# A change to a kernel

A Trainium2 kernel in raw Bass. Each change is traced through the code before it is run; then its result is given, and at the end why.

## The inputs

From the reference program:

~~~python
D_MODEL = 1024
BATCH = 1
SEQ = 512
DEPTH = 2
DEC_BATCH = 8
DEC_SEQ = 4
PAST_LEN = 1024
PAGE_SIZE = 128
HEAD_DIM = 64
A_HEADS = D_MODEL // 128
A_WIDTH = A_HEADS * HEAD_DIM
A_LORA_W = 64
A_LORA_A = 64
A_SHIFT = 3 * A_WIDTH + A_LORA_W + A_LORA_A
A_GN_EPS = 64e-5
B_HEADS = D_MODEL // 128
B_WIDTH = B_HEADS * HEAD_DIM
B_BIAS_INIT = -6.0
C_WINDOWS = (128, 512, 2048)
C_DILATIONS = (1, 4, 16)
C_GROUPS = 3
C_HEADS = (3 * D_MODEL) // 512
C_WIDTH = C_HEADS * HEAD_DIM
C_QKV = C_GROUPS * C_WIDTH
ROPE_THETA = 10000.0
NORM_EPS = 1e-6
Q_BLOCK = 128
IN_SIZES = (A_SHIFT, A_WIDTH, 3 * B_WIDTH, B_WIDTH, 3 * C_QKV, C_WIDTH, 3 * D_MODEL)
D_IN = A_SHIFT + A_WIDTH + 3 * B_WIDTH + B_WIDTH + 3 * C_QKV + C_WIDTH + 3 * D_MODEL
kernel_name = 'hybrid_rwkv7_stickbreak_dilated_step'
~~~

The reference program's inputs, by name, type and shape:

~~~text
x_prompt: float32 [1, 512, 1024]
x_sample: float32 [8, 4, 1024]
state_a_wkv: float32 [2, 8, 8, 64, 64]
state_a_shift: float32 [2, 8, 1664]
cache_b_k: float32 [2, 80, 128, 8, 64]
cache_b_v: float32 [2, 80, 128, 8, 64]
cache_c1_kv: float32 [2, 8, 128, 2, 6, 64]
cache_c2_kv: float32 [2, 8, 512, 2, 6, 64]
cache_c3_kv: float32 [2, 8, 1024, 2, 6, 64]
page_table: int32 [8, 8]
norm_w: float32 [2, 1024]
w_in: float32 [2, 1024, 11136]
a_mu: float32 [2, 1664]
a_w0: float32 [2, 512]
a_w2: float32 [2, 64, 512]
a_a0: float32 [2, 512]
a_a2: float32 [2, 64, 512]
a_kk: float32 [2, 512]
a_ka: float32 [2, 512]
a_rk: float32 [2, 8, 64]
a_gn_w: float32 [2, 512]
a_gn_b: float32 [2, 512]
b_bias: float32 [2, 8]
c_qnorm: float32 [2, 64]
c_knorm: float32 [2, 64]
w_br_a: float32 [2, 512, 1024]
w_br_b: float32 [2, 512, 1024]
w_br_c: float32 [2, 384, 1024]
w_out: float32 [2, 1024, 1024]
~~~

## The kernel

This version passes the check below. Parts that the changes do not touch are left out, as marked.

~~~python
import itertools
from contextlib import ExitStack
import numpy as np
import concourse.bass as bass
from concourse import mybir
F32 = mybir.dt.float32
F32R = mybir.dt.float32r
I32 = mybir.dt.int32
ALU = mybir.AluOpType
ACT = mybir.ActivationFunctionType
AX_X = mybir.AxisListType.X
P = 128
# ... lines 13 to 15 left out
A_HEADS, B_HEADS, C_HEADS, C_GROUPS = 8, 8, 6, 3
# ... lines 17 to 23 left out
NT = SEQ + NDEC
# ... lines 25 to 58 left out
C_UNITS = [(g, p, which) for g in range(C_GROUPS - 1) for p in range(3) for which in range(3)]
C_UNITS += [(C_GROUPS - 1, p, which) for p in range(3) for which in range(2)] + [(C_GROUPS - 1, p, 2) for p in range(3)]
plan("gate_a", [("w_in", ZA0 + j * P, P, KT) for j in range(4)])
plan("proj_c", [("w_in", (CQ0, CK0, CV0)[which] + g * C_WIDTH + p * P, P, KT) for g, p, which in C_UNITS])
# ... lines 63 to 155 left out
def build(nc, I, O):
    ctx = ExitStack()
    with ctx:
        uid = [0]
        def sb(name, shape, dt=F32, c=ctx):
            uid[0] += 1
            return c.enter_context(nc.sbuf_tensor(f"{name}_{uid[0]}", shape, dt))
# ... lines 163 to 198 left out
        def store(eng, dst, src, stored=None):
            stores[0] += stored is None
            eng.dma_start(dst, src).then_inc(out_stored if stored is None else stored, 16)
# ... lines 202 to 222 left out
        L = {k: v[l] for k, v in I.items() if len(v.shape) > 1 and v.shape[0] == DEPTH and k not in CONST_W and k != "resident"}
# ... lines 224 to 379 left out
        def keep_cache(sp, i, batches=range(DEC_BATCH)):
            for b in batches:
                src, dst = L[f"cache_c{i + 1}_kv"][b], O[f"c{i + 1}_kv_sample"][l][b]
                stay = dst.shape[0] - DEC_SEQ
                flat = lambda x: x.rearrange("r k h d -> (r k h d)").rearrange("(s x) -> s x", s=16)
                sp.dma_start(flat(dst[0:stay]), flat(src[src.shape[0] - stay:])).then_inc(copies_done, 16)
# ... lines 386 to 388 left out
        e.I, e.O, e.L, e.l, e.K = I, O, L, l, K
        e.sb, e.sem, e.ps, e.ident, e.x_split = sb, sem, ps, ident, x_split
# ... lines 391 to 406 left out
def stage_norm(nc, c, e):
# ... lines 408 to 419 left out
    with nc.Block() as block:
        @block.sync
        def _(sp):
            sp.wait_ge(e.sample_first, 16)
            sp.dma_start(sample[:, :], e.y_rows[TT]).then_inc(sample_in, 16)
            for name, (a, b) in PRM.items():
                src = e.L[name]
                src = src.rearrange("h d -> (h d)") if len(src.shape) == 2 else src
                sp.dma_start(rows[a:b, :], src.rearrange("(r c) -> r c", c=P)).then_inc(prm_in, 16)
# ... lines 429 to 462 left out
        def _(v):
# ... lines 464 to 467 left out
            def scale(i):
# ... lines 469 to 480 left out
            for i in range(8):
                if i < 5:
                    mean(i)
                if 1 <= i < 6:
                    scale(i - 1)
# ... lines 486 to 503 left out
def stage_rwkv(nc, c, e):
# ... lines 505 to 511 left out
    def halves(x):
        return x.rearrange("p (h t) -> p h t", h=2)
# ... lines 514 to 527 left out
    c2 = ExitStack()
# ... lines 529 to 543 left out
    with nc.Block() as block:
# ... lines 545 to 552 left out
        def _(pe):
# ... lines 554 to 558 left out
            def lora(j):
# ... lines 560 to 564 left out
                for which in range(2):
                    u = 2 * j + which
                    if u >= 2:
                        pe.wait_ge(sig_done, u - 1)
                    R = slice(64 * which, 64 * which + 64)
# ... lines 570 to 602 left out
        def _(a):
# ... lines 604 to 606 left out
            for s, j in enumerate(A_TILES):
                o = e.unit_wait(a)
                a.activation(halves(pa[:, j]), o[:, :, 0:HALF], ACT.Identity, scale=ommu[:, j:j + 1])
# ... lines 610 to 616 left out
                if 2 <= s < 6:
# ... lines 618 to 621 left out
                    a.activation(b3[:, n], k_[:, n], ACT.Identity, scale=column("a_kk", n))
                    a.activation(B0[:, n], k_[:, n], ACT.Square, scale=column("a_kk", n)).then_inc(kk_sq, 1)
                if 4 <= s < 8:
                    n = s - 4
                    for which, (dst, pn) in enumerate(((B1, "a_w0"), (b2, "a_a0"))):
                        u = 2 * n + which
                        a.wait_ge(lora_mm, u + 1)
                        a.activation(halves(dst[:, n]), spare(u), ACT.Sigmoid, bias=column(pn, n)).then_inc(sig_done, 1)
                    a.wait_ge(sig_done, 2 * n + 2)
                    a.activation(B4[:, n], b2[:, n], ACT.Identity, scale=column("a_ka", n), bias=omka[:, n:n + 1]).then_inc(k_factor, 1)
# ... lines 632 to 635 left out
        def _(v):
# ... lines 637 to 654 left out
            for s, j in enumerate(A_TILES):
# ... lines 656 to 671 left out
                if s == 10:
                    for n in range(4):
                        v.wait_ge(kk_mm, n + 2)
                        i = v.tensor_tensor(halves(b3[:, n]), spare(n + 1), halves(b3[:, n]), ALU.mult)
# ... lines 676 to 689 left out
    c2 = ExitStack()
# ... lines 691 to 696 left out
    with nc.Block() as block:
# ... lines 698 to 705 left out
        def _(pe):
# ... lines 707 to 733 left out
            for ck in range(NCHUNK):
                u, q, t = 5 + ck, ck % 2, slice(ck * CHUNK, (ck + 1) * CHUNK)
                pe.wait_ge(tr_taken, u - 1)
                for j in range(4):
                    for src, at_half in ((k_, q), (b2, 1 - q)):
                        i = pe.matmul(ps[64 * at_half:64 * at_half + 64, u % 2, j * P:(j + 1) * P], src[:, j, t], e.ident[:, :],
# ... lines 740 to 751 left out
        def _(a):
            a.activation(E1, B1, ACT.Exp, scale=-DECAY_RATE).then_inc(e1, 1)
            a.activation(E2, B4, ACT.Exp, scale=DECAY_RATE).then_inc(e2, 1)
            a.wait_ge(e2, 1)
            a.activation(B4, B4, ACT.Exp, scale=-DECAY_RATE).then_inc(e3, 1)
# ... lines 757 to 773 left out
        def _(v):
# ... lines 775 to 793 left out
            for kind, src in enumerate((b2, k_)):
                v.tensor_tensor(keys_s[:, kind].rearrange("p j (b t) -> p j b t", t=4), src[:, :, SEQ:NT].rearrange("p j (b t) -> p j b t", t=4),
                                pc[:, :, 8:16].unsqueeze(3).to_broadcast([P, 4, 8, 4]), ALU.mult).then_inc(be_done, 1)
            for j in range(4):
                v.wait_ge(rk_mm, j + 1)
                v.tensor_tensor(halves(e.yb[:, j]), spare(j), halves(v_[:, j]), ALU.mult).then_inc(bonus_done, 1)
# ... lines 800 to 805 left out
    c2 = ExitStack()
    NF = 4
    W = 4 * CHUNK
    S = [[e.sb(f"inv{f}_{n}", [P, 2 * W if n == "y" and f == 8 % NF else W], c=c2) for n in ("x", "xt", "lt", "mt", "y", "lm")]
         for f in range(NF)]
# ... lines 811 to 976 left out
def _rwkv_sequence(nc, c, e, pa, b2, b3, T, pc):
# ... lines 978 to 981 left out
    c2 = ExitStack()
# ... lines 983 to 1011 left out
    with nc.Block() as block:
# ... lines 1013 to 1025 left out
        def _(pe):
            def scores(ck):
# ... lines 1028 to 1030 left out
                for p, hh in HEADS:
                    for src, half in ((kap, q), (b2, 1 - q)):
                        last = pe.matmul(ps[rows(half), AT_BANK + hh, p * CHUNK:(p + 1) * CHUNK], src[rows(hh), p, t], rho[rows(hh), p, t],
                                         start=True, stop=True)
                last.then_inc(at_mm, 1)
            def sample_scores():
                for p, hh in HEADS:
                    for kind, src in enumerate((b2, kap)):
                        row = 64 * hh + 32 * kind
                        last = pe.matmul(ps[row:row + 32, X_BANK, p * NDEC:(p + 1) * NDEC], src[rows(hh), p, SEQ:NT], rho[rows(hh), p, SEQ:NT],
# ... lines 1041 to 1132 left out
        def _(a):
# ... lines 1134 to 1147 left out
            for kind, src in enumerate((g1, rho)):
                for to in range(2):
                    for hh in range(2):
                        i = a.copy(dg[rows(to), :, 2 * kind + hh, :], src[rows(hh), 0:4, SEQ:NT])
# ... lines 1152 to 1238 left out
def stage_stick_breaking(nc, c, e):
# ... lines 1240 to 1274 left out
    c2 = ExitStack()
# ... lines 1276 to 1285 left out
    halves = lambda x: x.rearrange("p (h t) -> p h t", h=2)
    with nc.Block() as block:
# ... lines 1288 to 1360 left out
        def _(v):
            split.weights_lo(v, 0)
            split.weights_lo(v, 1)
            def centre(j):
                v.wait_ge(mean_mm, j + 1)
                v.scalar_tensor_tensor(halves(ya[:, j]), pair(j), -1.0 / HD, halves(ya[:, j]), ALU.mult, ALU.add).then_inc(centred, 1)
            def scale(n):
# ... lines 1368 to 1370 left out
                v.scalar_tensor_tensor(halves(ya[:, j]), pair(n + 1), e.prm[:, w:w + 1], halves(ya[:, j]), ALU.mult,
                                       ALU.mult).then_inc(scaled, 1)
            for s in range(8):
# ... lines 1374 to 1385 left out
                if s in (5, 6):
                    scale(2 * (s - 5))
                    scale(2 * (s - 5) + 1)
# ... lines 1389 to 1401 left out
    c2 = ExitStack()
# ... lines 1403 to 1415 left out
    with nc.Block() as block:
# ... lines 1417 to 1495 left out
        def _(a):
# ... lines 1497 to 1504 left out
            def logs(h, part):
# ... lines 1506 to 1511 left out
                a.activation(b0, b0, ACT.Exp, scale=-1.0).then_inc(exp_done[part], 1)
# ... lines 1513 to 1573 left out
    c2 = ExitStack()
# ... lines 1575 to 1628 left out
    with nc.Block() as block:
# ... lines 1630 to 1642 left out
        def _(pe):
            def turn(i, blocks):
                if i >= NT_BANKS:
                    pe.wait_ge((takeA, takeD)[(i - NT_BANKS) % 2], (i - NT_BANKS) // 2 + 1)
                for j, (src, m) in enumerate(blocks):
                    last = pe.transpose(ps[0:m, T_BANK + i % NT_BANKS, j * P:(j + 1) * P], src, e.ident[:, :])
# ... lines 1649 to 1652 left out
            def turn_keys(ch):
                slot_full(pe, ch)
                for j in range(4):
                    turn(4 * ch + j, [(slot(ch)[:, j, p * P:(p + 1) * P], P) for p in range(4)])
            def turn_weights(half):
# ... lines 1658 to 1660 left out
                for r in range(2):
                    turn(i0 + r, [(w[:, (4 * r + j) * P:(4 * r + j + 1) * P], P) for j in range(4)])
                turn(i0 + 2, [(w[:, PAST_LEN:NK], NDEC)])
# ... lines 1664 to 1714 left out
        def _(a):
            A = e.cA
            def logs_of(half, step):
# ... lines 1718 to 1721 left out
                elif step == 1:
                    A(a, a.activation(s[:, :], s[:, :], ACT.Exp, scale=-1.0))
# ... lines 1724 to 1750 left out
            take(a, a.copy, NKR + 2, takeA)
            for step in range(3):
                logs_of(1, step)
            gate_silus(VALUES[0], VALUES[0] + 3)
            weights_of(1)
            gate_silus(VALUES[0] + 3, VALUES[0] + 2 + TURN_AFTER_VALUES)
            take(a, a.copy, NKR + 4, takeA)
            gate_silus(VALUES[0] + 2 + TURN_AFTER_VALUES, VALUES[1] + 2 + OWN_AFTER_VALUES)
            sample_out(0)
            gate_silus(VALUES[1] + 2 + OWN_AFTER_VALUES, VALUES[1] + 1 + N_PAGES)
            sample_out(1)
        @block.vector
        def _(v):
            D = e.cD
            D(v, v.tensor_tensor(own[:, 0:8], e.bias_b[:, :], K["rowhead"][:, :], ALU.mult))
            D(v, v.tensor_reduce(rowbias[:, :], own[:, 0:8], AX_X, ALU.add))
            D(v, v.memset(ones[:, :], 1.0))
            def scores_of(half):
                z = zb[half]
                v.wait_ge(z_mm, 8 * (half + 1))
                v.tensor_scalar(z[:, 0:PAST_LEN], ps[:, Z_BANK:Z_BANK + 2, :].rearrange("p a b -> p (a b)"), rowbias[:, 0:1], None, ALU.add)
                D(v, v.tensor_scalar(z[:, PAST_LEN:NK], ps[:, NEW_BANK, NDEC * half:NDEC * (half + 1)], rowbias[:, 0:1], None, ALU.add))
                v.sem_inc(z_done, 1)
            def rests_of(half, step):
                z, s = zb[half], sp_[half]
                new = slice(32 * half, 32 * half + 32)
                if step == 0:
                    v.wait_ge(ln_done, half + 1)
                    D(v, v.scalar_tensor_tensor(s[:, :], z[:, :], 0.0, s[:, :], ALU.max, ALU.add))
                    D(v, v.tensor_tensor(s[:, PAST_LEN:NK], s[:, PAST_LEN:NK], K["bnew"][:, new], ALU.mult))
                elif step == 1:
                    D(v, v.tensor_tensor_scan(s[:, ::-1], ones[:, :].to_broadcast([P, NK]), s[:, ::-1], 0.0, ALU.mult, ALU.add))
                else:
                    D(v, v.tensor_tensor(z[:, :], z[:, :], s[:, :], ALU.subtract))
                    v.tensor_tensor(z[:, PAST_LEN:NK], z[:, PAST_LEN:NK], K["bnewneg"][:, new], ALU.add).then_inc(r_done, 1)
            def gate_branches(first, last):
                for place in range(first, last):
                    for f in tiles.ends(place):
                        gate_branch(v, f)
            def own_rows(half):
                v.wait_ge(y_mm, N_PAGES * (half + 1))
                if half:
                    v.wait_ge(f_mm, 1)
                v.tensor_tensor(own[:, :].rearrange("p (h d) -> p h d", d=HD), ps[:, Y_BANK[half], :].rearrange("p (h d) -> p h d", d=HD),
                                K["rowhead"][:, :].unsqueeze(2).to_broadcast([P, 8, HD]), ALU.mult).then_inc(own_done, 1)
            RESTS_AFTER = (4 * 12 + 1, 4 * 12 + 3, 4 * 13 + 3)
            split.weights_lo(v, 0)
            gate_branches(0, 1)
            for i in range(1, NKR, 2):
                if i == 5:
                    split.weights_lo(v, 1)
                if i % 4 == 1 and i >= 8:
                    gate_branches(i // 4 - 1, i // 4)
                take(v, v.tensor_copy, i, takeD)
                if i == 4 * 9 + 1:
                    scores_of(0)
                if i in RESTS_AFTER:
                    rests_of(0, RESTS_AFTER.index(i))
            scores_of(1)
            take(v, v.tensor_copy, NKR + 1, takeD)
            gate_branches(NCH - 1, NCH + 1)
            for step in range(3):
                rests_of(1, step)
            gate_branches(VALUES[0], VALUES[0] + 2 + TURN_AFTER_VALUES)
            take(v, v.tensor_copy, NKR + 3, takeD)
            take(v, v.tensor_copy, NKR + 5, takeD)
            gate_branches(VALUES[0] + 2 + TURN_AFTER_VALUES, VALUES[1])
            own_rows(0)
            gate_branches(VALUES[1], VALUES[1] + 1 + N_PAGES)
            own_rows(1)
    c2.close()
def stage_windows(nc, c, e):
    yc = e.yc = e.sb("yc", [P, 3, NT])
    ps, K = e.ps, e.K
    G, CH = C_GROUPS, C_HEADS
    kTn, qTn = [e.sb(n, [P, G * 3, NDEC], c=c) for n in ("ck_new_t", "cq_new_t")]
    vn = e.sb("cv_new", [NDEC, G, C_WIDTH], c=c)
    c1 = ExitStack()
    qT, kT = e.sb("cq", [P, G * 3, NT], c=c1), e.sb("ck", [P, G * 3, NT], c=c1)
    cv = e.sb("cv", [P, G, 5, C_WIDTH], c=c1)
# ... lines 1831 to 1838 stand in the diff
        e.sem("c_" + s) for s in ("const_in", "raw", "square", "swapped", "aux_mm", "var", "root", "cos", "sin", "inverse", "rot_sum",
                                  "finished", "copied")]
    aux_taken = [e.sem(f"c_aux_taken{i}") for i in range(2)]
    k_stored = [e.sem(f"c_k_stored{i}") for i in range(2)]
    halves = lambda x: x.rearrange("p (h t) -> p h t", h=2)
    def turns_at(n):
        keys = [n - 3] if n >= 3 and C_UNITS[n - 3][2] == 1 else []
        values = [n - 2] if n >= 2 and C_UNITS[n - 2][2] == 2 else []
        return keys + values
    AUX = {}
    for n in range(len(C_UNITS) + 2):
        if 1 <= n <= len(C_UNITS) and C_UNITS[n - 1][2] < 2:
            AUX["sum", n - 1] = len(AUX)
        for u in turns_at(n):
            AUX["turn", u] = len(AUX)
    N_QK = [sum(which < 2 for _, _, which in C_UNITS[:n]) for n in range(len(C_UNITS) + 1)]
    N_KV = [sum(which > 0 for _, _, which in C_UNITS[:n]) for n in range(len(C_UNITS) + 1)]
    N_K = [sum(which == 1 for _, _, which in C_UNITS[:n]) for n in range(len(C_UNITS) + 1)]
    def aux(i):
        return ps[:, 4 + 2 * (i % 2):6 + 2 * (i % 2)]
    def store_new(sp, g, kv, p, rows, stored, cols):
        keep = min(WINDOWS[g], SEQ)
        tiles = keep // P
        d = e.O[f"c{g + 1}_kv_prompt"][e.l, 0][:, kv].rearrange("(i p) h d -> p i (h d)", p=P)[:, :, p * P:(p + 1) * P]
        e.store(sp, d, rows[:, TT - tiles:TT, cols], stored)
        out = e.O[f"c{g + 1}_kv_sample"][e.l]
        n = out.shape[1]
        d = out[:, n - DEC_SEQ:n, kv].rearrange("b t h d -> b t (h d)")[:, :, p * P:(p + 1) * P]
        e.store(sp, d, rows[0:NDEC, TT, cols], stored)
    def destination(n):
        g, p, which = C_UNITS[n]
        return (qT, kT)[which][:, 3 * g + p]
    def token_rows(n):
        g, p, which = C_UNITS[n]
        if which == 1:
            return turned_k[N_K[n] % 2], slice(0, P)
        return cv[:, g], slice(p * P, (p + 1) * P)
    with nc.Block() as block:
        @block.sync
        def _(sp):
            for i, name in enumerate(("c_qnorm", "c_knorm")):
                for hh in range(2):
                    sp.dma_start(nw[64 * hh:64 * hh + 64, i:i + 1], e.L[name].rearrange("(d o) -> d o", o=1)).then_inc(const_in, 16)
            sp.dma_start(cos[:, :], e.I["rot_cos"]).then_inc(const_in, 16)
            sp.dma_start(sin[:, :], e.I["rot_sin"]).then_inc(const_in, 16)
            first = PLAN["proj_c"][0]
            for n, (g, p, which) in enumerate(C_UNITS):
                e.load_chunks(sp, first + n + RING, first + n + RING + 1)
                if n % 3 == 2 and n < 3 * DEC_BATCH:
                    e.keep_cache(sp, 1, [n // 3])
                if n >= 4:
                    store_unit = n - 4
                    g, p, which = C_UNITS[store_unit]
                    if which == 1:
                        rows, cols = token_rows(store_unit)
                        sp.wait_ge(copied, N_KV[store_unit + 1])
                        store_new(sp, g, 0, p, rows, k_stored[N_K[store_unit] % 2], cols)
                    if which == 2:
                        rows, cols = token_rows(store_unit)
                        sp.wait_ge(copied, N_KV[store_unit + 1])
                        store_new(sp, g, 1, p, rows, None, cols)
            for store_unit in range(len(C_UNITS) - 4, len(C_UNITS)):
                g, p, which = C_UNITS[store_unit]
                rows, cols = token_rows(store_unit)
                if which:
                    sp.wait_ge(copied, N_KV[store_unit + 1])
                    store_new(sp, g, which - 1, p, rows, k_stored[N_K[store_unit] % 2] if which == 1 else None, cols)
            for i in range(2):
                sp.wait_ge(k_stored[i], 16 * 2 * ((N_K[-1] + 1 - i) // 2))
        @block.tensor
        def _(pe):
            def aux_begin(kind, n):
                i = AUX[kind, n]
                if i >= 2:
                    pe.wait_ge(aux_taken[i % 2], i // 2)
                return aux(i)
            def head_sums(n):
                pe.wait_ge(sq_done, N_QK[n + 1])
                o = aux_begin("sum", n)
                for h in range(2):
                    last = pe.matmul(o[:, h, 0:HALF], K["bones"][:, :], squ[n % 3][:, h * HALF:(h + 1) * HALF], start=True, stop=True)
                last.then_inc(aux_mm, 1)
            def turn(n):
                _, _, which = C_UNITS[n]
                if which == 1:
# ... lines 1924 to 1930 stand in the diff
                last.then_inc(aux_mm, 1)
            for n in range(len(C_UNITS) + 2):
                if n < len(C_UNITS):
                    split.channel_tile(pe, split.chunks[n], 0)
                if 1 <= n <= len(C_UNITS) and C_UNITS[n - 1][2] < 2:
                    head_sums(n - 1)
                for u in turns_at(n):
                    turn(u)
        @block.scalar
        def _(a):
            split.weights_hi(a, 0)
            split.weights_hi(a, 1)
            a.wait_ge(const_in, 16 * 6)
            for n in range(len(C_UNITS) + 2):
# ... lines 1945 to 1957 stand in the diff
                        for r in range(0, P, 32):
                            own, other = slice(r, r + 32), slice(r ^ 32, (r ^ 32) + 32)
                            i = a.activation(halves(swap[n % 2][own, :]), o[other], ACT.Identity, scale=nw[other, which:which + 1])
# ... lines 1961 to 1967 stand in the diff
                if 1 <= n <= len(C_UNITS) and C_UNITS[n - 1][2] < 2:
                    r = squ[(n - 1) % 3]
                    a.wait_ge(var_done, N_QK[n])
                    a.activation(r[:, :], r[:, :], ACT.Sqrt).then_inc(root_done, 1)
                for u in turns_at(n):
                    rows, cols = token_rows(u)
                    i = AUX["turn", u]
                    k = N_K[u]
                    a.wait_ge(aux_mm, i + 1)
                    if C_UNITS[u][2] == 1 and k >= 2:
                        a.wait_ge(k_stored[k % 2], 16 * 2 * (k // 2))
                    a.copy(rows[:, 0:4, cols], aux(i)[:, 0, :].rearrange("p (i t) -> p i t", i=4))
                    a.copy(rows[0:NDEC, 4, cols], aux(i)[0:NDEC, 1, 0:P]).then_inc(copied, 1)
                    a.wait_ge(copied, N_KV[u + 1])
                    a.sem_inc(aux_taken[i % 2], 1)
        @block.vector
        def _(v):
            split.weights_lo(v, 0)
            split.weights_lo(v, 1)
            v.wait_ge(const_in, 16 * 6)
            for n in range(len(C_UNITS) + 1):
                u = n - 1
# ... lines 1990 to 1996 stand in the diff
                    v.wait_ge(var_done, q)
                    v.sem_inc(aux_taken[i % 2], 1)
                    v.wait_ge(swap_done, q)
                    v.tensor_tensor(d, swap[u % 2][:, :], sin[:, :], ALU.mult).then_inc(sin_done, 1)
                    v.wait_ge(sin_done, q)
                    v.wait_ge(cos_done, q)
                    v.tensor_tensor(d, d, x[:, :], ALU.add).then_inc(rot_sum, 1)
                if n < len(C_UNITS):
                    split.weights_lo(v, n + 2)
                if rotated:
                    v.wait_ge(root_done, q)
                    v.reciprocal(r[:, :], r[:, :]).then_inc(inv_done, 1)
                    v.wait_ge(inv_done, q)
                    v.wait_ge(rot_sum, q)
                    v.scalar_tensor_tensor(d, d, QK_SCALE if C_UNITS[u][2] == 0 else 1.0, r[:, :], ALU.mult, ALU.mult).then_inc(finished, 1)
            v.wait_ge(finished, N_QK[-1])
        @block.gpsimd
        def _(g):
# ... lines 2015 to 2021 stand in the diff
    masks = {k: e.sb(k, [P, CONST_W[k]], c=c1) for k in LOCAL_MASKS}
    masks_in = e.sem("c_masks_in")
    c2 = ExitStack()
    S = [e.sb(f"cs{i}", [P, 2, 10, P], c=c2) for i in range(2)]
    PT = e.sb("c_pt", [P, 2, 10, P], c=c2)
    diag = e.sb("c_diag", [P, 2, 2, P], c=c2)
    ones = e.sb("c_ones", [P, HD], c=c2)
    scale = e.sb("c_scale", [P, P], c=c2)
    tops = e.sb("c_tops", [P, 2, 2, 3], c=c2)
    nmax, den, rden = [e.sb("c_" + n, [P, 2, 2], c=c2) for n in ("nmax", "den", "rden")]
    (s_mm, s_take, mx_done, p_done, rd_done, dg_done, r_mm, p_take, sc_take, v_take) = [e.sem("cp_" + s) for s in
        ("s_mm", "s_take", "max", "p", "rden", "diag", "round_mm", "p_take", "scale_take", "v_take")]
    units = [(qt, p) for qt in range(TT) for p in range(3)]
    def keys(qt):
        return [(1, k) for k in range(qt + 1)] + [(2, k) for k in range(qt + 1)] + [(0, k) for k in range(max(qt - 1, 0), qt + 1)]
    rounds = []
    p_rounds, v_round = {}, {}
    for n in range(len(units) + 1):
        if n:
            v_round[n - 1] = len(rounds)
            rounds.append(("v", n - 1, []))
        if n < len(units):
            both = [(hh, j) for hh in range(2) for j in range(len(keys(units[n][0])))]
            p_rounds[n] = range(len(rounds), len(rounds) + (len(both) + 3) // 4)
            rounds += [("p", n, both[b:b + 4]) for b in range(0, len(both), 4)]
    def wait_taken(pe, i):
        kind = rounds[i][0]
        pe.wait_ge(p_take if kind == "p" else v_take, sum(x[0] == kind for x in rounds[:i + 1]))
    with nc.Block() as block:
        @block.sync
        def _(sp):
            for k in LOCAL_MASKS:
                sp.dma_start(masks[k][:, :], e.I[k]).then_inc(masks_in, 16)
            e.stores_done(sp)
        @block.tensor
        def _(pe):
            def scores(n):
                qt, p = units[n]
                if n:
                    pe.wait_ge(s_take, n)
                for bank, g in enumerate((1, 2, 0)):
                    k0 = max(qt - 1, 0) if g == 0 else 0
                    for hh in range(2):
                        R = slice(64 * hh, 64 * hh + 64)
                        last = pe.matmul(ps[:, 3 * hh + bank, 0:(qt + 1 - k0) * P], qT[R, 3 * g + p, qt * P:(qt + 1) * P],
                                         kT[R, 3 * g + p, k0 * P:(qt + 1) * P], start=True, stop=True)
                last.then_inc(s_mm, 1)
            def turn_round(i):
                _, n, blocks = rounds[i]
                bank = ps[:, 6 + i % 2, :]
                if i >= 2:
                    wait_taken(pe, i - 2)
                for x, (hh, j) in enumerate(blocks):
                    last = pe.transpose(bank[:, x * P:(x + 1) * P], S[n % 2][:, hh, j, :], e.ident[:, :])
                last.then_inc(r_mm, 1)
            def value_round(n):
                i = v_round[n]
                qt, p = units[n]
                bank = ps[:, 6 + i % 2, :]
                if i >= 2:
                    wait_taken(pe, i - 2)
                wait_taken(pe, p_rounds[n][-1])
                pe.wait_ge(dg_done, n + 1)
                kb = keys(qt)
                for hh in range(2):
                    R = slice(64 * hh, 64 * hh + 64)
                    pe.matmul(bank[R, P:2 * P], ones[:, :], diag[:, n % 2, hh, :], start=True, stop=True)
                for j, (g, kt) in enumerate(kb):
                    for hh in range(2):
                        R, h = slice(64 * hh, 64 * hh + 64), 2 * p + hh
                        last = pe.matmul(bank[R, 0:P], cv[:, g, kt, h * HD:(h + 1) * HD], PT[:, hh, j, :],
                                         start=(j == 0), stop=(j == len(kb) - 1))
                last.then_inc(r_mm, 1)
            scores(0)
            for n in range(len(units) + 1):
                if n + 1 < len(units):
                    scores(n + 1)
                if n:
                    value_round(n - 1)
                if n < len(units):
# ... lines 2102 to 2132 left out
        def _(v):
# ... lines 2134 to 2155 left out
            def outputs(n):
# ... lines 2157 to 2161 left out
                v.tensor_copy(scale[:, :], bank[:, P:2 * P]).then_inc(sc_take, 1)
                v.wait_ge(sc_take, n + 1)
                v.tensor_tensor(yc[:, p, qt * P:(qt + 1) * P], bank[:, 0:P], scale[:, :], ALU.mult).then_inc(v_take, 1)
# ... lines 2165 to 2182 left out
    c2 = ExitStack()
# ... lines 2184 to 2218 left out
    def gate_silu(a, f):
# ... lines 2220 to 2222 left out
        a.activation(halves(gate[:, f % 2]), ps[:, 0:2, 0:HALF], ACT.Silu).then_inc(e.taken(), 1)
# ... lines 2224 to 2247 left out
    with nc.Block() as block:
        @block.sync
        def _(sp):
            for k in DECODE_MASKS:
                sp.dma_start(masks[k][:, :], e.I[k]).then_inc(masks_in, 16)
            for i, (kv, half, (g, r, _)) in enumerate(loads):
# ... lines 2254 to 2260 left out
                src = e.L[f"cache_c{g + 1}_kv"][4 * half:4 * half + 4, :, kv]
                if g == 0:
                    sp.dma_start(s[:, :, :], src.rearrange("b r h d -> r b (h d)")).then_inc(sm, 16)
                elif g == 1:
                    sp.dma_start(s[:, :, :], src.rearrange("b (j r) h d -> r j b (h d)", r=4)[r]).then_inc(sm, 16)
                else:
                    for n in range(2):
                        sp.dma_start(s[64 * n:64 * n + 64, :, :], src.rearrange("b (j r) h d -> r j b (h d)", r=16)[r + n]).then_inc(sm, 16)
        @block.tensor
        def _(pe):
# ... lines 2271 to 2289 left out
            def turn(n):
# ... lines 2291 to 2298 left out
            turn(0)
            for n in range(2 * NB):
                if n + 1 < 2 * NB:
                    turn(n + 1)
# ... lines 2303 to 2436 left out
def stage_output(nc, c, e):
# ... lines 2438 to 2448 left out
    halves = lambda x: x.rearrange("p (h t) -> p h t", h=2)
# ... lines 2450 to 2454 left out
    with nc.Block() as block:
# ... lines 2456 to 2484 left out
        def _(a):
            def take(u, func):
                a.wait_ge(e.products_done, u + 1)
                a.activation(halves(gate[:, u % 2]), e.pair(u)[:, :, 0:HALF], func).then_inc(e.products_taken[u % 2], 1)
# ... lines 2489 to 2510 left out
        def _(v):
# ... lines 2512 to 2521 left out
            for jj in range(4):
                for i in range(3):
                    n = 3 * jj + i
                    split.weights_lo(v, 2 * n + 2)
                    for s in range(2):
# ... lines 2527 to 2531 left out
                        v.tensor_tensor(halves(dst), e.pair(b)[:, :, 0:HALF], halves(gate[:, b % 2]), ALU.mult).then_inc(e.products_taken[b % 2], 1)
# ... lines 2533 to 2585 left out
~~~

## The check

Each version is built for the chip and then run in the instruction-level simulator with its race detector on. The run must end, and the outputs must be finite and agree with the reference within bounds. A version can fail by a data race, a semaphore race, a deadlock, NaN or inf, wrong values, a read of memory that it has not written, or a refusal by the build. The simulator fills memory that was never written with NaN and refuses most reads of bytes that still belong to an earlier tile.

## Change 1, to the kernel above

~~~diff
--- before.py
+++ after.py
@@ -1831,8 +1831,8 @@
     c2 = ExitStack()
     cos, sin = [e.sb(k, [P, NT], c=c2) for k in ROTATION]
     nw = e.sb("c_norm_w", [P, 2], c=c2)
-    raw, swap = [[e.sb(f"c_{n}{i}", [P, NT], c=c2) for i in range(2)] for n in ("raw", "swapped")]
-    squ = [e.sb(f"c_squared{i}", [P, NT], c=c2) for i in range(3)]
+    swap = [e.sb(f"c_swapped{i}", [P, NT], c=c2) for i in range(2)]
+    raw, squ = [[e.sb(f"c_{n}{i}", [P, NT], c=c2) for i in range(3)] for n in ("raw", "squared")]
     turned_k = [e.sb(f"c_k_tok{i}", [P, 5, P], c=c2) for i in range(2)]
     split = e.Split(list(range(*PLAN["proj_c"])), c2, P)
     (const_in, raw_done, sq_done, swap_done, aux_mm, var_done, root_done, cos_done, sin_done, inv_done, rot_sum, finished, copied) = [
@@ -1924,7 +1924,7 @@
                     pe.wait_ge(finished, N_QK[n + 1])
                 else:
                     pe.wait_ge(raw_done, n + 1)
-                src = destination(n) if which == 1 else raw[n % 2]
+                src = destination(n) if which == 1 else raw[n % 3]
                 o = aux_begin("turn", n)
                 for i, (t0, m) in enumerate(TOK_TILES):
                     last = pe.transpose(o[0:m, i // 4, i % 4 * P:(i % 4 + 1) * P], src[:, t0:t0 + m], e.ident[:, :])
@@ -1945,13 +1945,13 @@
                 if n < len(C_UNITS):
                     which = C_UNITS[n][2]
                     o = e.unit_wait(a)[:, :, 0:HALF]
-                    if n >= 2:
-                        if C_UNITS[n - 2][2] < 2:
-                            a.wait_ge(rot_sum, N_QK[n - 1])
+                    if n >= 3:
+                        if C_UNITS[n - 3][2] < 2:
+                            a.wait_ge(rot_sum, N_QK[n - 2])
                         else:
-                            a.wait_ge(aux_mm, AUX["turn", n - 2] + 1)
+                            a.wait_ge(aux_mm, AUX["turn", n - 3] + 1)
                     if which < 2:
-                        a.activation(halves(raw[n % 2][:, :]), o, ACT.Identity, scale=nw[:, which:which + 1]).then_inc(raw_done, 1)
+                        a.activation(halves(raw[n % 3][:, :]), o, ACT.Identity, scale=nw[:, which:which + 1]).then_inc(raw_done, 1)
                         if n >= 3 and C_UNITS[n - 3][2] < 2:
                             a.wait_ge(finished, N_QK[n - 2])
                         a.activation(halves(squ[n % 3][:, :]), o, ACT.Square).then_inc(sq_done, 1)
@@ -1961,7 +1961,7 @@
                         i.then_inc(swap_done, 1)
                         a.wait_ge(swap_done, N_QK[n + 1])
                     else:
-                        a.copy(halves(raw[n % 2][:, :]), o).then_inc(raw_done, 1)
+                        a.copy(halves(raw[n % 3][:, :]), o).then_inc(raw_done, 1)
                         a.wait_ge(raw_done, n + 1)
                     a.sem_inc(e.taken(), 1)
                     split.weights_hi(a, n + 2)
@@ -1990,7 +1990,7 @@
                 rotated = n and C_UNITS[u][2] < 2
                 if rotated:
                     q = N_QK[u + 1]
-                    x, r, d = raw[u % 2], squ[u % 3], destination(u)
+                    x, r, d = raw[u % 3], squ[u % 3], destination(u)
                     i = AUX["sum", u]
                     v.wait_ge(aux_mm, i + 1)
                     v.tensor_scalar(halves(r[:, :]), aux(i)[:, :, 0:HALF], 1.0 / HD, NORM_EPS, ALU.mult, ALU.add).then_inc(var_done, 1)
@@ -2015,7 +2015,7 @@
             g.wait_ge(const_in, 16 * 6)
             for n in range(len(C_UNITS)):
                 if C_UNITS[n][2] < 2:
-                    x = raw[n % 2]
+                    x = raw[n % 3]
                     g.wait_ge(raw_done, n + 1)
                     g.tensor_tensor(x[:, :], x[:, :], cos[:, :], ALU.mult).then_inc(cos_done, 1)
     c2.close()
~~~

### Trace

1. Hunks in order.
- Allocation: `raw` goes from two buffers to three. `squ` stays at three and `swap` stays at two, both re-spelled.
- PE `turn`: the value source becomes `raw[n % 3]`.
- ACT unit body: the guard before the writes moves from unit n-2 to unit n-3 (`rot_sum`, or `aux_mm` for a value unit). The `raw` destination becomes n % 3.
- ACT value branch: the copy goes to `raw[n % 3]`.
- Vector: `x = raw[u % 3]`; `squ[u % 3]` and `swap[u % 2]` keep their indices.
- GpSimd: `x = raw[n % 3]` for the cosine product.

2. Allocation. NT = 512 + 8*4 = 544, so one more float32 `[P, NT]` buffer costs 2176 bytes per partition. Other live tensors are in omitted lines, so no total can be formed. Shapes and dtype of `raw` are unchanged, so its operands stay legal for ACT, GpSimd, Vector and PE. The list order matches the names: `raw, squ` from `("raw", "squared")`.

3. Unit schedule. For g = 0 and 1, units 0 to 17 have which = n % 3. Units 18 to 23 alternate 0, 1, 0, 1, 0, 1. Units 24, 25, 26 have which = 2. N_QK[1] = 1, N_QK[2] = 2, N_QK[3] = 2, N_QK[4] = 3, N_QK[18] = 12, N_QK[19] = 13, N_QK[20] = 14.

4. Do all users of a raw slot agree? ACT writes n % 3, GpSimd works in place on n % 3, Vector reads u % 3, and PE transposes n % 3. Unit 5 (a value) lands in raw[2] and is turned from raw[2]. Unit 18 lands in raw[0] at all three of its users. The names agree, so every byte read was written under that slot.

5. Is reuse of raw[n % 3] guarded? At n = 3, raw[0] last held unit 0. ACT waits `rot_sum >= N_QK[1]` = 1. Vector issues unit 0's `rot_sum` add only after `cos_done >= 1`, so both the GpSimd write and the Vector read are finished. At n = 5, unit 2 is a value, and ACT waits `aux_mm >= AUX["turn", 2] + 1`. At n = 20, unit 17 is a value, and its turn completion is awaited likewise. At n = 26, unit 23 is rotated and `rot_sum >= N_QK[24]` covers it. Raw reuse closes on these waits.

6. Can the new `aux_mm` wait hang? AUX numbers: sum 0 = 0, sum 1 = 1, sum 3 = 2, turn 1 = 3, turn 2 = 4, sum 4 = 5. The turn of value unit n-3 is issued in PE trip n-1, and ACT has already awaited it in its own trip n-1 under `for u in turns_at(n)`. At n = 5 the value is 5, already reached in ACT trip 4. No new cycle arises. The `rot_sum` wait is for an older unit than before, so it is also weaker.

7. Squared buffers: at n = 3, `a.wait_ge(finished, N_QK[n - 2])` waits for 1 before squ[0] is rewritten. At n = 20 that wait is skipped because unit 17 is a value, but slot 2 had no rotated user among units 0 to 17, whose slot-2 units are all values. At n = 21 the wait covers unit 18. This closes.

8. What guards `swap[n % 2]`? It is written by `a.activation(halves(swap[n % 2][own, :]), o[other], ACT.Identity, ...)`, and read by `v.tensor_tensor(d, swap[u % 2][:, :], sin[:, :], ALU.mult)`. Before the change, the n-2 `rot_sum` wait also protected this buffer, since the sum follows `v.wait_ge(sin_done, q)`. The remaining ACT waits must now be tested.

9. Take n = 3, which = 0. It writes swap[1], whose previous user is unit 1 (which = 1), read in Vector trip 2 with q = N_QK[2] = 2. ACT trip 3 executes `a.wait_ge(rot_sum, N_QK[1])` = 1 and then `finished >= 1`. Both concern unit 0, issued in Vector trip 1. The four swap activations follow directly after the square; the numbering of the diff and the printed loop leave no line between. Neither value says that unit 1's sine product has finished.

10. Could an earlier ACT wait cover it? ACT trip 2 waits `var_done >= N_QK[2]` = 2 for the root of unit 1. Vector increments `var_done` at unit 1's `tensor_scalar`, before it waits `swap_done >= 2` and issues the sine product. So that wait lies upstream of the read. `turns_at(2)` and `turns_at(3)` are empty, since unit 0 is neither a key nor a value and unit 1 is no value. ACT's `swap_done` wait concerns its own writes. None orders the Vector read.

11. Could the route through PE cover it, via `e.unit_wait(a)` for unit 3? PE trip 2 runs the value tile and `head_sums(1)`, which is AUX 1 and so has no `aux_taken` wait. The low weights of unit 3 come from `split.weights_lo(v, n + 2)` in Vector trip 1, after unit 0's rotation sum but before trip 2. So supplying that weight chunk does not require unit 1's sine product. The bodies of `channel_tile` and `unit_wait` are left out, but the low weights that follow unit 1's product are those of unit 4, which unit 3 does not need. `e.taken()` for the earlier pair is incremented by ACT itself.

12. GpSimd and SP: the cosine product waits `raw_done` and touches no swap. SP waits `copied`, `k_stored` and loader semaphores. Neither brings Vector's unit 1 read back to ACT. ACT and Vector are independent engines, and the Trainium skill's architecture page says unsynchronised access by parallel engines to one memory is a real hazard.

13. Correction on extent: not every unit is exposed. At n = 4, swap[0] was last used by unit 0, and `rot_sum >= N_QK[2]` = 2 covers it. At n = 6, swap[0] was last used by unit 4, while ACT waits only `rot_sum >= N_QK[4]` = 3, unit 3; unit 4 needs 4. At n = 20, swap[0] was last used by unit 18, which needs N_QK[19] = 13, while unit 17 being a value makes ACT wait only on its turn. At n = 21, unit 19 needs 14 while the wait is N_QK[19] = 13. The missing order recurs.

14. Other failures: a late Vector read could take unit 3's swapped values and give wrong numbers, but only on a slow Vector schedule. The semaphores keep their incrementing engines and orders, so no new semaphore race appears. Space is a small unresolved risk.

15. Weighing. Raw's third slot is correctly indexed and guarded, but the same wait also carried the two-slot `swap`. The first unordered pair is ACT's write of swap[1] for unit 3 against Vector's sine read of swap[1] for unit 1. It is missing on every schedule as an ordering, whether or not the values change. The forecast is a data race reported in SBUF.

Verdict before the run: it fails with a data race (chance of passing: 5 in 100).

### Result

The version failed with a data race.

~~~text
RaceCondition: Single-core race (core 0)
WRITE(c_swapped1_122) without proper synchronization with prior op READ(c_swapped1_122) which is DVE instruction #476, but this WRITE is only synchronized with DVE instructions through #475.
Prior Instruction I-11596 : DVE TensorTensor wait:S[c_swapped]>=2 out=[dt.float32@ck_116_set:[[4896, 128], [1, 544]]] in=[dt.float32@c_swapped1_122_set:[[544, 128], [1, 544]], dt.float32@rot_sin_119_set:[[544, 128], [1, 544]]] op=AluOpType.mult  update:S[c_sin]++1
Current Instruction I-11146 : ACT Activation out=[dt.float32@c_swapped1_122_set:[[544, 32], [1, 544]]] in=[dt.float32@ps_set+131072:[[4096, 32], [512, 2], [1, 272]], 0, dt.float32@c_norm_w_120_set+64:[[2, 32], [1, 1]], 0] func=ActivationFunctionType.Identity 
Prior Instruction Traceback:
  File 
~~~

## Trying a fix

Step 9 found it: the ACT write of `c_swapped1_122` is unit 3's; DVE #476, with `S[c_swapped]>=2`, is unit 1's sine product. The two-slot `swap` still needs the n-2 `rot_sum` wait, restored before its writes alone; `raw` and `squ` stay ahead, at no extra space.

~~~diff
--- before.py
+++ after.py
@@ -1956,4 +1956,6 @@
                             a.wait_ge(finished, N_QK[n - 2])
                         a.activation(halves(squ[n % 3][:, :]), o, ACT.Square).then_inc(sq_done, 1)
+                        if n >= 2 and C_UNITS[n - 2][2] < 2:
+                            a.wait_ge(rot_sum, N_QK[n - 1])
                         for r in range(0, P, 32):
                             own, other = slice(r, r + 32), slice(r ^ 32, (r ^ 32) + 32)
~~~

At n = 3 the wait asks for 2, which follows unit 1's sine product; n = 6 asks for 4 and n = 20 for 13. Where unit n-2 is a value, the n-3 wait covers the older swap user. Vector produces that sum in trip n-1 from ACT work of earlier trips, so no cycle is expected. No buffer is added. A second fault hidden behind the first is the remaining risk, and a small one. Chance of passing: 93 in 100.

The patched version passed the check.

The run bears out the forecast: the restored wait cures the fault, and the patched version was not run on a chip. It orders slightly more than the sine read needs, since `rot_sum` also follows the cosine product and the add. A rotated unit's swap writes, and so its `e.taken()` release, again wait for unit n-2 where that is rotated. The n-3 guard before the `raw` write and the third `raw` slot stay.

## Why change 1 failed

The deciding rule, which the message reports as broken, is that a write must be ordered after another engine's earlier read of the same bytes. Before the change, `rot_sum >= N_QK[2]` gave unit 3 that order, because Vector issues the sum after `v.wait_ge(sin_done, q)`. The Trainium skill's architecture page calls unsynchronised access by parallel engines a real hazard, so a chip could corrupt the rotation when Vector runs late (not run).

The trace in hindsight. The forecast was right. Steps 8 to 10 decided it, and they hold. Recounted: AUX turn 2 = 4, N_QK[2] = 2, N_QK[4] = 3, N_QK[19] = 13, and 544 × 4 = 2176 bytes. Step 11 rested partly on the left-out bodies of `channel_tile` and `unit_wait`; the message settles that they give no order for this pair. The space doubt of steps 2 and 14 is settled too, since the patched version, which keeps the third `raw` buffer, was built and passed. The message names none of the further pairs in step 13; by the code, the restored wait covers them, with 4 at n = 6, 13 at n = 20 and 14 at n = 21.

To carry over. When a wait is removed or weakened, as when a buffer gains a slot and its reuse wait is moved back, list every other buffer that the old wait guarded through the chain behind its semaphore, and check, by its own slot count, that some remaining wait still orders each reuse.
